# Scratch tiles for the low half of V in the GLA chunk scan: how many there are and how token tiles index them

A Trainium2 kernel in Tile, reviewed for correctness before it was run.

## The reference

~~~python
import math
import jax, jax.numpy as jnp
from jax import lax
import numpy as np
D_MODEL = 1024
BATCH = 1
SEQ = 2048
DEPTH = 1
CHUNK = 64
N_MIXERS = 4
EPS = 1e-6
GLA_HEADS = 4
GLA_DK = (D_MODEL // 2) // GLA_HEADS
GLA_DV = D_MODEL // GLA_HEADS
GLA_GATE_RANK = 16
GLA_TAU = 16.0
GLA_IN = 2 * GLA_HEADS * GLA_DK + 2 * GLA_HEADS * GLA_DV + GLA_GATE_RANK
POOL_WINDOWS = (2, 4, 8, 16)
POOL_GROUPS = len(POOL_WINDOWS)
POOL_GW = D_MODEL // POOL_GROUPS
SSD_DINNER = 2 * D_MODEL
SSD_HEADDIM = 64
SSD_HEADS = SSD_DINNER // SSD_HEADDIM
SSD_GROUPS = 4
SSD_HPG = SSD_HEADS // SSD_GROUPS
SSD_STATE = 128
SSD_CONV = 4
SSD_CONV_DIM = SSD_DINNER + 2 * SSD_GROUPS * SSD_STATE
SSD_IN = SSD_DINNER + SSD_CONV_DIM + SSD_HEADS
SB_HEADS = 16
SB_HEADDIM = D_MODEL // SB_HEADS
SB_QBLOCK = 128
FFN_DIM = 2816
FFN_CONV = 3
kernel_name = 'hybrid_chunk_causal_encoder'
def rms_normalize(x):
    xf = x.astype(jnp.float32)
    y = xf * lax.rsqrt(jnp.mean(xf * xf, axis=-1, keepdims=True) + EPS)
    return y.astype(x.dtype)
def rmsnorm(x, w):
    return rms_normalize(x) * w
def causal_dwconv(u, w, b):
    K = w.shape[0]
    L = u.shape[1]
    up = jnp.pad(u, ((0, 0), (K - 1, 0), (0, 0)))
    out = up[:, K - 1:K - 1 + L] * w[K - 1] + b
    for k in range(K - 1):
        out = out + up[:, k:k + L] * w[k]
    return out
def to_chunks(a):
    b_, l_ = a.shape[:2]
    return jnp.moveaxis(a.reshape(b_, l_ // CHUNK, CHUNK, *a.shape[2:]), 1, 0)
def from_chunks(a):
    a = jnp.moveaxis(a, 0, 1)
    return a.reshape(a.shape[0], a.shape[1] * a.shape[2], *a.shape[3:])
def gla_mixer(h, w_in, w_gate2, b_gate, norm_w, w_out):
    b_, l_, _ = h.shape
    hk, hv = GLA_HEADS * GLA_DK, GLA_HEADS * GLA_DV
    proj = h @ w_in
    q, k, v, r, glr = jnp.split(proj, [hk, 2 * hk, 2 * hk + hv, 2 * hk + 2 * hv], axis=-1)
    q = q.reshape(b_, l_, GLA_HEADS, GLA_DK).astype(jnp.float32) * (GLA_DK ** -0.5)
    k = k.reshape(b_, l_, GLA_HEADS, GLA_DK).astype(jnp.float32)
    v = v.reshape(b_, l_, GLA_HEADS, GLA_DV).astype(jnp.float32)
    log_a = jax.nn.log_sigmoid((glr @ w_gate2 + b_gate).astype(jnp.float32)) / GLA_TAU
    log_a = log_a.reshape(b_, l_, GLA_HEADS, GLA_DK)
    qc, kc, vc, lac = to_chunks(q), to_chunks(k), to_chunks(v), to_chunks(log_a)
    g = jnp.cumsum(lac, axis=2)
    g_end = g[:, :, -1]
    k_dec = kc * jnp.exp(g_end[:, :, None] - g)
    def body(state, inp):
        q_c, kd_c, v_c, ge_c = inp
        state = state * jnp.exp(ge_c)[..., None] + jnp.einsum('bshk,bshv->bhkv', kd_c, v_c)
        o = jnp.einsum('bqhk,bhkv->bqhv', q_c, state)
        return state, o
    s0 = jnp.zeros((b_, GLA_HEADS, GLA_DK, GLA_DV), jnp.float32)
    _, o = lax.scan(body, s0, (qc, k_dec, vc, g_end))
    o = rms_normalize(from_chunks(o)).reshape(b_, l_, hv) * norm_w
    o = o.astype(h.dtype) * jax.nn.silu(r)
    return o @ w_out
def pool_mixer(h, w_grp, b_grp, scale):
    b_, l_, d_ = h.shape
    hf = h.astype(jnp.float32)
    cs = jnp.concatenate([jnp.zeros((b_, 1, d_), jnp.float32), jnp.cumsum(hf, axis=1)], axis=1)
    t1 = jnp.arange(1, l_ + 1, dtype=jnp.float32)
    outs = []
    for gi, win in enumerate(POOL_WINDOWS):
        sl = slice(gi * POOL_GW, (gi + 1) * POOL_GW)
        c = cs[..., sl]
        lower = jnp.concatenate([jnp.zeros((b_, win - 1, POOL_GW), jnp.float32), c[:, :l_ + 1 - win]], axis=1)
        mean = (c[:, 1:] - lower) / jnp.minimum(t1, float(win))[None, :, None]
        dlt = (mean - hf[..., sl]).astype(h.dtype)
        outs.append(dlt @ w_grp[gi] + b_grp[gi])
    return jnp.concatenate(outs, axis=-1) * scale
def ssd_mixer(h, w_in, conv_w, conv_b, dt_bias, a_log, d_skip, norm_w, w_out):
    b_, l_, _ = h.shape
    G, HG, P, N = SSD_GROUPS, SSD_HPG, SSD_HEADDIM, SSD_STATE
    proj = h @ w_in
    z, xbc, dt = jnp.split(proj, [SSD_DINNER, SSD_DINNER + SSD_CONV_DIM], axis=-1)
    xbc = jax.nn.silu(causal_dwconv(xbc, conv_w, conv_b))
    xs, bm, cm = jnp.split(xbc, [SSD_DINNER, SSD_DINNER + G * N], axis=-1)
    xs = xs.reshape(b_, l_, G, HG, P)
    bm = bm.reshape(b_, l_, G, N)
    cm = cm.reshape(b_, l_, G, N)
    dt = jax.nn.softplus((dt + dt_bias).astype(jnp.float32)).reshape(b_, l_, G, HG)
    a_h = -jnp.exp(a_log.astype(jnp.float32)).reshape(G, HG)
    causal = jnp.tril(jnp.ones((CHUNK, CHUNK), bool))
    def body(state, inp):
        x_c, b_c, c_c, dt_c = inp
        acs = jnp.cumsum(dt_c * a_h, axis=1)
        seg = acs[:, :, None] - acs[:, None, :]
        lmat = jnp.exp(jnp.where(causal[None, :, :, None, None], seg, -jnp.inf))
        xdt = x_c * dt_c[..., None]
        cb = jnp.einsum('btgn,bsgn->btsg', c_c, b_c)
        y = jnp.einsum('btsg,btsgh,bsghp->btghp', cb, lmat, xdt)
        y = y + jnp.einsum('btgn,bghpn,btgh->btghp', c_c, state, jnp.exp(acs))
        decay_end = jnp.exp(acs[:, -1:] - acs)
        state = state * jnp.exp(acs[:, -1])[..., None, None] + jnp.einsum('bsgn,bsgh,bsghp->bghpn', b_c, decay_end, xdt)
        return state, y
    s0 = jnp.zeros((b_, G, HG, P, N), jnp.float32)
    _, ys = lax.scan(body, s0, (to_chunks(xs), to_chunks(bm), to_chunks(cm), to_chunks(dt)))
    y = from_chunks(ys) + d_skip.reshape(G, HG)[..., None] * xs
    y = y.reshape(b_, l_, SSD_DINNER) * jax.nn.silu(z)
    y = rms_normalize(y.reshape(b_, l_, G, SSD_DINNER // G)).reshape(b_, l_, SSD_DINNER) * norm_w
    return y.astype(h.dtype) @ w_out
def sb_mixer(h, w_qkv, w_out):
    b_, l_, _ = h.shape
    q, k, v = jnp.split(h @ w_qkv, 3, axis=-1)
    q = q.reshape(b_, l_, SB_HEADS, SB_HEADDIM).transpose(0, 2, 1, 3) * (SB_HEADDIM ** -0.5)
    k = k.reshape(b_, l_, SB_HEADS, SB_HEADDIM).transpose(0, 2, 1, 3)
    v = v.reshape(b_, l_, SB_HEADS, SB_HEADDIM).transpose(0, 2, 1, 3)
    nb = l_ // SB_QBLOCK
    qb = jnp.moveaxis(q.reshape(b_, SB_HEADS, nb, SB_QBLOCK, SB_HEADDIM), 2, 0)
    starts = jnp.arange(nb, dtype=jnp.int32) * SB_QBLOCK
    key_pos = jnp.arange(l_, dtype=jnp.int32)
    def block(inp):
        q_i, start = inp
        zt = jnp.einsum('bhqd,bhkd->bhqk', q_i, k).astype(jnp.float32)
        qpos = start + jnp.arange(SB_QBLOCK, dtype=jnp.int32)
        mask = key_pos[None, :] < qpos[:, None]
        log_1mb = jnp.where(mask, jax.nn.log_sigmoid(-zt), 0.0)
        rc = lax.cumsum(log_1mb, axis=3, reverse=True)
        surv = jnp.concatenate([rc[..., 1:], jnp.zeros_like(rc[..., :1])], axis=-1)
        att = jnp.where(mask, jnp.exp(jax.nn.log_sigmoid(zt) + surv), 0.0)
        return jnp.einsum('bhqk,bhkd->bhqd', att.astype(v.dtype), v)
    o = lax.map(block, (qb, starts))
    o = jnp.moveaxis(o, 0, 2).reshape(b_, SB_HEADS, l_, SB_HEADDIM)
    o = o.transpose(0, 2, 1, 3).reshape(b_, l_, D_MODEL)
    return o @ w_out
def conv_ffn(h, w_up, conv_w, conv_b, w_down):
    u = causal_dwconv(h @ w_up, conv_w, conv_b)
    g, val = jnp.split(u, 2, axis=-1)
    return (jax.nn.silu(g) * val) @ w_down
def setup_inputs(seed: int = 0) -> dict:
    key = jax.random.key(seed)
    ks = list(jax.random.split(key, 40))
    f32 = jnp.float32
    def nrm(i, shape, scale):
        return jax.random.normal(ks[i], shape, f32) * scale
    n_a = len(range(0, DEPTH, N_MIXERS))
    n_b = len(range(1, DEPTH, N_MIXERS))
    n_c = len(range(2, DEPTH, N_MIXERS))
    n_d = len(range(3, DEPTH, N_MIXERS))
    dt0 = jnp.exp(jax.random.uniform(ks[20], (n_c, SSD_HEADS), f32) * (math.log(0.1) - math.log(0.001)) + math.log(0.001))
    return {
        'x': nrm(0, (BATCH, SEQ, D_MODEL), 1.0),
        'mix_norm_w': 1.0 + nrm(1, (DEPTH, D_MODEL), 0.02),
        'ffn_norm_w': 1.0 + nrm(2, (DEPTH, D_MODEL), 0.02),
        'final_norm_w': 1.0 + nrm(3, (D_MODEL,), 0.02),
        'gla_w_in': nrm(4, (n_a, D_MODEL, GLA_IN), D_MODEL ** -0.5),
        'gla_w_gate2': nrm(5, (n_a, GLA_GATE_RANK, GLA_HEADS * GLA_DK), GLA_GATE_RANK ** -0.5),
        'gla_b_gate': nrm(6, (n_a, GLA_HEADS * GLA_DK), 0.1),
        'gla_norm_w': 1.0 + nrm(7, (n_a, GLA_HEADS * GLA_DV), 0.02),
        'gla_w_out': nrm(8, (n_a, GLA_HEADS * GLA_DV, D_MODEL), (GLA_HEADS * GLA_DV) ** -0.5),
        'pool_w': nrm(9, (n_b, POOL_GROUPS, POOL_GW, POOL_GW), POOL_GW ** -0.5),
        'pool_b': nrm(10, (n_b, POOL_GROUPS, POOL_GW), 0.02),
        'pool_scale': 1.0 + nrm(11, (n_b, D_MODEL), 0.02),
        'ssd_w_in': nrm(12, (n_c, D_MODEL, SSD_IN), D_MODEL ** -0.5),
        'ssd_conv_w': nrm(13, (n_c, SSD_CONV, SSD_CONV_DIM), SSD_CONV ** -0.5),
        'ssd_conv_b': nrm(14, (n_c, SSD_CONV_DIM), 0.02),
        'ssd_dt_bias': dt0 + jnp.log(-jnp.expm1(-dt0)),
        'ssd_a_log': jnp.log(jax.random.uniform(ks[15], (n_c, SSD_HEADS), f32, 1.0, 16.0)),
        'ssd_d': 1.0 + nrm(16, (n_c, SSD_HEADS), 0.02),
        'ssd_norm_w': 1.0 + nrm(17, (n_c, SSD_DINNER), 0.02),
        'ssd_w_out': nrm(18, (n_c, SSD_DINNER, D_MODEL), SSD_DINNER ** -0.5),
        'sb_w_qkv': nrm(19, (n_d, D_MODEL, 3 * D_MODEL), D_MODEL ** -0.5),
        'sb_w_out': nrm(21, (n_d, D_MODEL, D_MODEL), D_MODEL ** -0.5),
        'ffn_w_up': nrm(22, (DEPTH, D_MODEL, 2 * FFN_DIM), D_MODEL ** -0.5),
        'ffn_conv_w': nrm(23, (DEPTH, FFN_CONV, 2 * FFN_DIM), FFN_CONV ** -0.5),
        'ffn_conv_b': nrm(24, (DEPTH, 2 * FFN_DIM), 0.02),
        'ffn_w_down': nrm(25, (DEPTH, FFN_DIM, D_MODEL), FFN_DIM ** -0.5),
    }
def reference(x, mix_norm_w, ffn_norm_w, final_norm_w,
              gla_w_in, gla_w_gate2, gla_b_gate, gla_norm_w, gla_w_out,
              pool_w, pool_b, pool_scale,
              ssd_w_in, ssd_conv_w, ssd_conv_b, ssd_dt_bias, ssd_a_log, ssd_d, ssd_norm_w, ssd_w_out,
              sb_w_qkv, sb_w_out,
              ffn_w_up, ffn_conv_w, ffn_conv_b, ffn_w_down):
    for i in range(DEPTH):
        m, j = i % N_MIXERS, i // N_MIXERS
        h = rmsnorm(x, mix_norm_w[i])
        if m == 0:
            y = gla_mixer(h, gla_w_in[j], gla_w_gate2[j], gla_b_gate[j], gla_norm_w[j], gla_w_out[j])
        elif m == 1:
            y = pool_mixer(h, pool_w[j], pool_b[j], pool_scale[j])
        elif m == 2:
            y = ssd_mixer(h, ssd_w_in[j], ssd_conv_w[j], ssd_conv_b[j], ssd_dt_bias[j], ssd_a_log[j],
                          ssd_d[j], ssd_norm_w[j], ssd_w_out[j])
        else:
            y = sb_mixer(h, sb_w_qkv[j], sb_w_out[j])
        x = x + y.astype(x.dtype)
        h = rmsnorm(x, ffn_norm_w[i])
        x = x + conv_ffn(h, ffn_w_up[i], ffn_conv_w[i], ffn_conv_b[i], ffn_w_down[i]).astype(x.dtype)
    return rmsnorm(x, final_norm_w)
_drawn_inputs = setup_inputs
def setup_inputs(seed=0):
    import zlib
    import numpy as np
    out = dict(_drawn_inputs(seed))
    spreads = {}
    factors = {'ffn_norm_w': 4.098, 'final_norm_w': 3.001, 'gla_norm_w': 5.053, 'ffn_conv_b': 4.27}
    for name, (base, spread) in spreads.items():
        noise = np.random.default_rng([zlib.crc32(name.encode()), seed]).standard_normal(out[name].shape)
        drawn = base * np.exp(spread * noise) if base else spread * noise
        out[name] = __import__('jax').numpy.asarray(drawn.astype(out[name].dtype))
    for name, factor in factors.items():
        out[name] = (out[name] * factor).astype(out[name].dtype)
    return out
~~~

## The kernel before

This version deadlocked:

~~~text
DeadlockException: Deadlock detected!
Tile u_0_1_2802 (needed by I-3098, InstTensorCopy from kernel.py::507) is waiting for a slot of tag 'u' of pool 'sp' (bufs=2); all of that tag's slots are held by u_0_0_2794, u_0_22_2795.
Tile nw_mix1_5088 (needed by I-5089, InstDMACopy from kernel.py::216) is waiting for a slot of tag 'nw' of pool 'sp' (bufs=1); all of that tag's slots are held by nw_ffn0_2355.
Tile x1_1_0_8075 (needed by I-8076, InstDMACopy from kernel.py::260) is waiting for a slot of tag 'x1' of pool 'sp' (bufs=4); all of that tag's slots are held by x1_0_0_92, x1_0_1_96, x1_0_2_102, x1_0_3_104.
Tile kk_0_3_2_712 (needed by I-714, InstTensorCopy from kernel.py::429) is waiting for a slot of tag 'kk' of pool 'sp' (bufs=2); all of that tag's slots are held by kk_0_3_0_659, kk_0_3_1_673.
Tile vv_0_3_2_713 (needed by I-716, InstTensorCopy from kernel.py::431) is waiting for a slot of tag 'vv' of pool 'sp' (bufs=2); all of that tag's slots are held by vv_0_3_0_660, vv_0_3_1_674.
Tile rs_0_0_0_896 (needed by I-897, InstActivation from kernel.py::397) is waiting for a slot of tag 'rs' of pool 'sp' (bufs=4); all of that tag's slots are held by rs_0_3_0_265, rs_0_3_1_334, rs_0_3_2_394, rs_0_3_3_444.
[cut]
~~~

~~~python
import heapq
import itertools
from contextlib import ExitStack
import concourse.bass as bass
import concourse.tile as tile
from concourse import mybir
from concourse.masks import make_identity
from concourse._compat import with_exitstack
F32 = mybir.dt.float32
F32R = mybir.dt.float32r
BF16 = mybir.dt.bfloat16
AF = mybir.ActivationFunctionType
ALU = mybir.AluOpType
P = 128
EPS = 1e-6
def f32(ap):
    return ap.bitcast(F32)
@with_exitstack
def hybrid_kernel(
    ctx: ExitStack,
    tc: tile.TileContext,
    x: bass.AP,
    mix_norm_w: bass.AP,
    ffn_norm_w: bass.AP,
    final_norm_w: bass.AP,
    w_in: bass.AP,
    w_gate2: bass.AP,
    b_gate: bass.AP,
    gla_norm_w: bass.AP,
    w_out: bass.AP,
    w_up: bass.AP,
    conv_w: bass.AP,
    conv_b: bass.AP,
    w_down: bass.AP,
    out: bass.AP,
):
    nc = tc.nc
    x = x[0]
    out = out[0]
    w_in, w_gate2, gla_norm_w, w_out = w_in[0], w_gate2[0], gla_norm_w[0], w_out[0]
    w_up, conv_w, conv_b, w_down = w_up[0], conv_w[0], conv_b[0], w_down[0]
    S, D = x.shape
    F = w_down.shape[0]
    H, DK, DV, RANK = 4, 128, 256, 16
    CH = 64
    T = 512
    NB = S // T
    NT = T // P
    KT = D // P
    NF = F // P
    NCH = T // CH
    QSCALE = float(DK) ** -0.5
    ITAU = 1.0 / 16.0
    GRP = 2
    HEADS = [3, 0, 1, 2]
    HG = HEADS[0]
    WB = 24
    AB = 8
    RB = 3
    PACE = 1.4
    WX = 1
    DLY = 4.5
    NLY = 5.5
    TB1 = 11.0
    FD0 = 38
    FDS = 5.0
    KVA = 2
    ALY = 6.0
    TA0 = 1.5
    TB0 = 4.0
    TB2 = 2.5
    AF0 = 6
    cst = ctx.enter_context(tc.tile_pool(name="cst", bufs=1))
    hp = ctx.enter_context(tc.tile_pool(name="hp", bufs=1))
    wp = ctx.enter_context(tc.tile_pool(name="wp", bufs=1))
    sp = ctx.enter_context(tc.tile_pool(name="sp", bufs=1))
    ps = ctx.enter_context(tc.tile_pool(name="ps", bufs=4, space=bass.MemoryType.PSUM))
    def mm_ps(name):
        return ps.tile([P, 512], F32, tag="mm", name=name, bufs=4)
    def aux_ps(name):
        return ps.tile([P, 512], F32, tag="aux", name=name, bufs=4)
    ident = cst.tile([P, P], F32, name="ident")
    make_identity(nc, ident)
    neghalf = cst.tile([P, 1], F32, name="neghalf")
    nc.gpsimd.memset(neghalf, -0.5)
    later = cst.tile([P, P], F32R, name="later")
    IW = 2 * NCH - 2
    inchunk = cst.tile([P, IW], F32R, name="inchunk")
    def masks():
        later_f = sp.tile([P, 512], F32, tag="t2k", name="later_f", bufs=4)
        nc.gpsimd.memset(later_f[:, :P], 1.0)
        nc.gpsimd.affine_select(
            out=later_f[:, :P], in_=later_f[:, :P], compare_op=ALU.is_gt, fill=0.0,
            base=0, pattern=[[-1, P]], channel_multiplier=1,
        )
        nc.gpsimd.memset(later_f[CH:P, 0:CH], 0.0)
        nc.vector.tensor_copy(later, later_f[:, :P])
        ind_f = sp.tile([P, 512], F32, tag="t2k", name="ind_f", bufs=4)
        nc.gpsimd.memset(ind_f[:, :IW], 0.0)
        nc.gpsimd.memset(ind_f[0:CH, NCH - 2:NCH - 1], 1.0)
        nc.gpsimd.memset(ind_f[CH:P, NCH - 1:NCH], 1.0)
        nc.vector.tensor_copy(inchunk, ind_f[:, :IW])
    cw = cst.tile([P, 4, 2 * NF], F32, name="cw")
    nwT = cst.tile([P, KT], F32, name="nwT")
    def vectors():
        rows = sp.tile([P, 512], F32, tag="t2k", name="rows", bufs=4)
        for k in range(3):
            nc.sync.dma_start(rows[:2 * NF, k * P:(k + 1) * P], conv_w[k].rearrange("(f p) -> f p", p=P))
        nc.sync.dma_start(rows[:2 * NF, 3 * P:4 * P], conv_b.rearrange("(f p) -> f p", p=P))
        rows2 = sp.tile([P, 512], F32, tag="t2k", name="rows2", bufs=4)
        nc.sync.dma_start(rows2[:KT, :P], gla_norm_w.rearrange("(f p) -> f p", p=P))
        pt = aux_ps("pt_c")
        for k in range(4):
            nc.tensor.transpose(pt[:, k * 2 * NF:(k + 1) * 2 * NF], rows[:2 * NF, k * P:(k + 1) * P], ident[:2 * NF, :2 * NF])
        nc.vector.tensor_copy(cw.rearrange("p a b -> p (a b)"), pt[:, :8 * NF])
        pt = aux_ps("pt_n")
        nc.tensor.transpose(pt[:, :KT], rows2[:KT, :P], ident[:KT, :KT])
        nc.vector.tensor_copy(nwT, pt[:, :KT])
    w2s = cst.tile([P, 512], F32R, name="w2s")
    def gate_weights():
        w2raw = sp.tile([P, 512], F32, tag="t2k", name="w2raw", bufs=4)
        nc.gpsimd.memset(w2raw[32:64, :], 0.0)
        for i in range(3):
            nc.sync.dma_start(w2raw[i * RANK:(i + 1) * RANK, :], w_gate2)
        for i in range(2):
            nc.sync.dma_start(w2raw[64 + i:65 + i, :], b_gate)
        nc.vector.tensor_copy(w2s[0:66, :], w2raw[0:66, :])
        for r in (slice(32, 64), slice(64, 66)):
            nc.vector.tensor_sub(w2s[r, :], w2raw[r, :], f32(w2s[r, :]))
        nc.vector.tensor_copy(w2s[64:65, :], w2raw[64:65, :])
    state = [cst.tile([P, DV], F32, name=f"state{h}") for h in range(H)]
    halo = cst.tile([P, 2 * NF, 2], F32, name="halo")
    gstk = cst.tile([P, T], F32R, name="gstk")
    qhi = cst.tile([P, NT, 3 * CH], F32R, name="qhi")
    qlo = cst.tile([P, NT, 3 * CH], F32R, name="qlo")
    vlz = [cst.tile([P, 2, DV], F32R, name=f"vlz{i}") for i in range(2)]
    def fills():
        for t in vlz:
            nc.gpsimd.memset(f32(t[CH:P, 0, :]), 0.0)
            nc.gpsimd.memset(f32(t[0:CH, 1, :]), 0.0)
        for h in range(H):
            nc.gpsimd.memset(state[h], 0.0)
        nc.gpsimd.memset(halo, 0.0)
        nc.gpsimd.memset(f32(gstk[32:64, :]), 0.0)
        nc.gpsimd.memset(f32(gstk[64:66, :]), 1.0)
        nc.gpsimd.memset(f32(qhi[:, :, CH:2 * CH]), 0.0)
        nc.gpsimd.memset(f32(qlo[:, :, CH:2 * CH]), 0.0)
    def split(hi, lo, src, scale=None):
        if scale is None:
            nc.scalar.copy(hi, src)
            nc.vector.tensor_sub(lo, src, f32(hi))
        else:
            nc.scalar.activation(hi, src, AF.Copy, scale=scale)
            nc.vector.scalar_tensor_tensor(lo, src, scale, f32(hi), op0=ALU.mult, op1=ALU.subtract)
    class Weights:
        def __init__(self):
            self.specs, self.raws, self.out = [], {}, {}
            self.emitted, self.loaded, self.freed, self.credit = 0, 0, 0, 0.0
            self.first, self.count = {}, {}
        def add(self, key, loads, width=512):
            self.first[key] = 2 * len(self.specs)
            self.count[key] = 2 * len(loads)
            for i, (ds, scales) in enumerate(loads):
                self.specs.append((f"{key}_{i}", ds, scales, width))
        def load(self):
            if self.loaded < len(self.specs):
                n, ds, _, _ = self.specs[self.loaded]
                raw = wp.tile([P, 2, 512], F32, tag="raw", name=f"raw_{n}", bufs=RB)
                for view, src in ds:
                    nc.sync.dma_start(view(raw), src)
                self.raws[self.loaded] = raw
                self.loaded += 1
        def emit(self):
            i = self.emitted
            n, _, scales, w = self.specs[i // 2]
            while self.loaded <= i // 2:
                self.load()
            raw = self.raws[i // 2]
            hi = wp.tile([P, 512], F32R, tag="w", name=f"wh_{n}_{i % 2}", bufs=WB)
            lo = wp.tile([P, 512], F32R, tag="w", name=f"wl_{n}_{i % 2}", bufs=WB)
            split(hi[:, :w], lo[:, :w], raw[:, i % 2, :w], None if scales is None else scales[i % 2])
            self.out[i] = (hi, lo)
            self.emitted += 1
            if i % 2 == 1:
                del self.raws[i // 2]
                while self.loaded < self.emitted // 2 + RB:
                    if self.loaded >= len(self.specs):
                        break
                    self.load()
        def get(self, key, j=None):
            f, n = self.first[key], self.count[key]
            j = n - 1 if j is None else j
            while self.emitted <= f + j:
                self.emit()
            return self.out[f + j]
        def free(self, n=1):
            self.freed += n
        def pace(self, us):
            self.credit = min(self.credit + us / PACE, 1.5)
            while self.credit >= 1 and self.emitted < 2 * len(self.specs) and 2 * (self.emitted - self.freed) + 2 + WX <= WB:
                self.credit -= 1
                self.emit()
    W = Weights()
    def rstd_of(src, n, name, junk=None):
        if junk is None:
            junk = sp.tile([P, 1024], BF16, tag="t2k", name=f"junk_{name}", bufs=4)
        ssq = sp.tile([P, 1], F32, tag="ssq", name=f"ssq_{name}", bufs=4)
        nc.scalar.activation(junk[:, :n], src, AF.Square, accum_out=ssq)
        var = sp.tile([P, 1], F32, tag="var", name=f"var_{name}", bufs=4)
        nc.vector.tensor_scalar(var, ssq, 1.0 / n, EPS, op0=ALU.mult, op1=ALU.add)
        rstd = sp.tile([P, 1], F32, tag="rstd", name=f"rstd_{name}", bufs=4)
        nc.gpsimd.tensor_tensor(rstd, var, neghalf, op=ALU.pow)
        return rstd
    def norm_weight(w, name):
        nw = sp.tile([P, D], F32, tag="nw", name=f"nw_{name}", bufs=1)
        nc.sync.dma_start(nw, w.partition_broadcast(P))
        return nw
    def transpose_split(src, hi, lo, tt, name):
        for g in range(KT // 4):
            pt = aux_ps(f"pt_{name}_{g}")
            for j in range(4):
                kt = 4 * g + j
                nc.tensor.transpose(pt[:, j * P:(j + 1) * P], src[:, kt * P:(kt + 1) * P], ident)
            pv = pt.rearrange("p (a b) -> p a b", b=P)
            sl = (slice(None), slice(4 * g, 4 * g + 4), slice(tt * P, (tt + 1) * P))
            split(hi[sl], lo[sl], pv)
        ready.add(name)
    seq = itertools.count()
    clock = {"now": 0.0, "busy": False}
    delayed = []
    def later_do(us, fn):
        heapq.heappush(delayed, (clock["now"] + us, next(seq), fn))
        if us <= 0:
            adv(0)
    def adv(us):
        clock["now"] += us
        if clock["busy"]:
            return
        clock["busy"] = True
        W.pace(us)
        while delayed and delayed[0][0] <= clock["now"]:
            heapq.heappop(delayed)[-1]()
        clock["busy"] = False
    ready = set()
    def need(*what):
        while not ready.issuperset(what):
            heapq.heappop(delayed)[-1]()
    def mm3(ps_ap, n, pairs, used=None):
        for i, ((ah, al), (bh, bl)) in enumerate(pairs):
            nc.tensor.matmul(ps_ap, ah, bl, start=(i == 0), stop=False)
            nc.tensor.matmul(ps_ap, al, bh, start=False, stop=False)
            nc.tensor.matmul(ps_ap, ah, bh, start=False, stop=(i == n - 1))
            if used is not None:
                used(i)
            adv(3 * 0.216 * ps_ap.free_size() / 512)
    def big(name):
        return hp.tile([P, KT, T], F32R, tag="big", name=name, bufs=4)
    def load_x(b, tt, tag="x"):
        xt = sp.tile([P, D], F32, tag=tag, name=f"{tag}_{b}_{tt}", bufs=2 if tag == "x" else NT)
        nc.sync.dma_start(xt, x[b * T + tt * P:b * T + (tt + 1) * P, :])
        return xt
    def phase_a(b, tt, hT, nw, xt, h, us):
        rstd = rstd_of(xt, D, f"a{b}_{tt}", h if h is not xt else None)
        nc.vector.scalar_tensor_tensor(h, xt, rstd, nw, op0=ALU.mult, op1=ALU.mult)
        later_do(us, lambda: transpose_split(h, hT[0], hT[1], tt, f"a{b}_{tt}"))
    gate = {}
    def gate_rows(b, tt, pr):
        gr = sp.tile([P, RANK], F32R, tag="gr", name=f"gr_{b}_{tt}", bufs=2)
        gs = sp.tile([P, 3, RANK], F32, tag="gs", name=f"gs_{b}_{tt}", bufs=2)
        g = pr[:, DV:DV + RANK]
        nc.scalar.copy(gr, g)
        nc.vector.tensor_copy(gs[:, 0, :], f32(gr))
        nc.vector.tensor_copy(gs[:, 2, :], f32(gr))
        nc.vector.tensor_sub(gs[:, 1, :], g, f32(gr))
        later_do(2.0, lambda: gate_x(b, tt, gs))
    def gate_x(b, tt, gs):
        if tt == 0:
            gate["pt"] = aux_ps(f"pt_g{b}")
        pt = gate["pt"]
        nc.tensor.transpose(pt[:3 * RANK, tt * P:(tt + 1) * P], gs.rearrange("p a b -> p (a b)"), ident)
        if tt == NT - 1:
            nc.scalar.copy(gstk[0:3 * RANK, :], pt[:3 * RANK, :])
            ready.add(f"g{b}")
    def phase_b2(b, t0, t1, t2):
        dec = sp.tile([P, H, NCH], F32, tag="dec", name=f"dec_{b}")
        E2 = [sp.tile([P, 2, H * DK], F32, tag="x", name=f"E_{b}_{i}", bufs=2) for i in range(NT // 2)]
        E = [E2[tt // 2][:, tt % 2, :] for tt in range(NT)]
        es, pzs, L, pges = [], [], [], []
        def softplus():
            need(f"g{b}")
            for tt in range(NT):
                pz = aux_ps(f"pz_{b}_{tt}")
                nc.tensor.matmul(pz, gstk[0:66, tt * P:(tt + 1) * P], w2s[0:66, :], start=True, stop=True)
                e = sp.tile([P, 512], F32, tag="t2k", name=f"e_{b}_{tt}", bufs=4)
                nc.scalar.activation(e, pz, AF.Abs)
                nc.scalar.activation(e, e, AF.Exp, scale=-1.0)
                es.append(e)
                pzs.append(pz)
            for tt in range(NT):
                nc.scalar.activation(es[tt], es[tt], AF.Ln, bias=1.0)
                nc.vector.scalar_tensor_tensor(es[tt], pzs[tt], 0.0, es[tt], op0=ALU.min, op1=ALU.subtract)
            for tt in range(2):
                halves(tt)
        def halves(tt):
            lh = hp.tile([P, T], F32R, tag="oa", name=f"lh_{b}_{tt}", bufs=AB)
            ll = hp.tile([P, T], F32R, tag="oa", name=f"ll_{b}_{tt}", bufs=AB)
            split(lh, ll, es[tt])
            L.append((lh, ll))
        def sums(tt):
            if tt + 2 < NT:
                halves(tt + 2)
            pd = mm_ps(f"pd_{b}_{tt}")
            for i in range(2):
                nc.tensor.matmul(pd, later, L[tt][1 - i], start=(i == 0), stop=(i == 1))
            if tt == 0:
                pges.append(aux_ps(f"pge_{b}"))
            ind = inchunk[:, NCH - 2 - 2 * tt:2 * NCH - 2 - 2 * tt]
            for i in range(2):
                nc.tensor.matmul(pges[0][:NCH, :], ind, L[tt][1 - i], start=(tt == 0 and i == 0), stop=(tt == NT - 1 and i == 1))
            nc.scalar.activation(E[tt], pd, AF.Exp, scale=ITAU)
        def ends():
            dc = sp.tile([P, 512], F32, tag="t2k", name=f"dc_{b}", bufs=4)
            nc.scalar.activation(dc[:NCH, :], pges[0][:NCH, :], AF.Exp, scale=ITAU)
            later_do(1.5, lambda: decs(dc))
        def decs(dc):
            pt = aux_ps(f"pdec_{b}")
            for h in range(H):
                nc.tensor.transpose(pt[:, h * NCH:(h + 1) * NCH], dc[:NCH, h * DK:(h + 1) * DK], ident[:NCH, :NCH])
            nc.vector.tensor_copy(dec.rearrange("p a b -> p (a b)"), pt[:, :H * NCH])
            for r in gate["raw"]:
                nc.scalar.activation(r, r, AF.Silu)
            gate["open"] = True
            ready.add(f"gates{b}")
        later_do(t0, softplus)
        for tt in range(NT):
            later_do(t0 + t1 + t2 * tt, lambda tt=tt: sums(tt))
        later_do(t0 + t1 + t2 * NT, ends)
        return E, dec
    wv = w_in.rearrange("(kt p) c -> p kt c", p=P)
    OQ, OK_, OV, OR = 0, H * DK, 2 * H * DK, 2 * H * DK + H * DV
    wov = w_out.rearrange("(vt p) c -> p vt c", p=P)
    wuv = w_up.rearrange("(kt p) c -> p kt c", p=P)
    def part(a, b, w):
        return lambda raw: raw[:, :, a:b] if w is None else raw.rearrange("p a b -> p (a b)").rearrange("p (a b) -> p a b", b=w)[:, a:b, :]
    def add_r(b, h):
        c = OR + h * DV
        if h == HG:
            W.add(f"r{b}_{h}", [([(part(0, DV + RANK, None), wv[:, 2 * g:2 * g + 2, c:c + DV + RANK])], None) for g in range(KT // 2)], DV + RANK)
            return
        W.add(f"r{b}_{h}", [([(part(0, 4, DV), wv[:, 4 * g:4 * g + 4, c:c + DV])], None) for g in range(KT // 4)])
    def add_qkv(b, h):
        cols = ((OQ + h * DK, 0, DK), (OK_ + h * DK, DK, 2 * DK), (OV + h * DV, 2 * DK, 2 * DK + DV))
        W.add(f"q{b}_{h}", [
            ([(part(o, e, None), wv[:, 2 * g:2 * g + 2, c:c + e - o]) for c, o, e in cols], None) for g in range(KT // 2)
        ])
    def add_o(b, dh):
        W.add(f"o{b}_{dh}", [
            (
                [(part(0, 512, None), wov[:, 2 * g:2 * g + 2, dh * 512:(dh + 1) * 512])],
                [nwT[:, 2 * g + j:2 * g + j + 1] for j in range(2)],
            ) for g in range(KT // 2)
        ])
    def add_u(b, f):
        W.add(f"u{b}_{f}", [([(part(0, KT, P), wuv[:, :, c * P:(c + 1) * P])], None) for c in (f, NF + f)])
    def add_d(b, f):
        W.add(f"d{b}_{f}", [([(part(0, 512, None), w_down[f * P:(f + 1) * P, :].rearrange("p (a c) -> p a c", a=2))], None)])
    def w_r(b, h, kt):
        if h == HG:
            hi, lo = W.get(f"r{b}_{h}", kt)
            return hi[:, :DV + RANK], lo[:, :DV + RANK]
        hi, lo = W.get(f"r{b}_{h}", kt // 2)
        o = (kt % 2) * DV
        return hi[:, o:o + DV], lo[:, o:o + DV]
    def w_q(b, h, kt, a, e):
        hi, lo = W.get(f"q{b}_{h}", kt)
        return hi[:, a:e], lo[:, a:e]
    def w_u(b, f, i, kt):
        hi, lo = W.get(f"u{b}_{f}", 2 * i + kt // 4)
        o = (kt % 4) * P
        return hi[:, o:o + P], lo[:, o:o + P]
    def hs(hT, kt, sl):
        return hT[0][:, kt, sl], hT[1][:, kt, sl]
    def comp_r_tile(b, h, hT, tt, rs):
        pr = mm_ps(f"pr_{b}_{h}_{tt}")
        ts = slice(tt * P, (tt + 1) * P)
        need(f"a{b}_{tt}")
        n = DV + (RANK if h == HG else 0)
        every = 1 if h == HG else 2
        mm3(pr[:, :n], KT, ((hs(hT, kt, ts), w_r(b, h, kt)) for kt in range(KT)), lambda i: W.free() if tt == NT - 1 and (i + 1) % every == 0 else None)
        if h == HG:
            gate_rows(b, tt, pr)
        r = sp.tile([P, DV], F32, tag="rs", name=f"rs_{b}_{h}_{tt}", bufs=4)
        if not gate["open"]:
            nc.scalar.copy(r, pr[:, :DV])
            gate["raw"].append(r)
        else:
            nc.scalar.activation(r, pr[:, :DV], AF.Silu)
        rs.append(r)
    def comp_q(b, h, hT):
        pq = mm_ps(f"pq_{b}_{h}")
        mm3(pq, KT, ((w_q(b, h, kt, 0, DK), hs(hT, kt, slice(0, T))) for kt in range(KT)))
        pv = pq.rearrange("p (a c s) -> p a c s", c=2, s=CH)
        for c in range(2):
            sl = (slice(None), slice(None), slice(2 * c * CH, (2 * c + 1) * CH))
            nc.scalar.activation(qhi[sl], pv[:, :, c, :], AF.Copy, scale=QSCALE)
            nc.vector.scalar_tensor_tensor(qlo[sl], pv[:, :, c, :], QSCALE, f32(qhi[sl]), op0=ALU.mult, op1=ALU.subtract)
    def comp_kv(b, h, hT, E, dec, rs, oT):
        N = DK + DV
        pps = []
        def product(tt):
            pp = mm_ps(f"pkv_{b}_{h}_{tt}")
            ts = slice(tt * P, (tt + 1) * P)
            mm3(pp[:, :N], KT, ((hs(hT, kt, ts), w_q(b, h, kt, DK, 512)) for kt in range(KT)), lambda i: W.free() if tt == NT - 1 else None)
            pps.append(pp)
        ahead = KVA if h == HG and b == 0 else 1
        for tt in range(NT):
            n = f"{b}_{h}_{tt}"
            while len(pps) < max(ahead, tt + 1):
                product(len(pps))
            pp = pps[tt]
            need(f"gates{b}")
            kd = sp.tile([P, DK], F32, tag="kd", name=f"kd_{n}", bufs=2)
            nc.vector.tensor_mul(kd, pp[:, :DK], E[tt][:, h * DK:(h + 1) * DK])
            kk = sp.tile([P, 2, DK], F32R, tag="kk", name=f"kk_{n}", bufs=2)
            vv = sp.tile([P, 2, DV], F32R, tag="vv", name=f"vv_{n}", bufs=2)
            vl = vlz[tt % 2]
            for c in range(2):
                own, oth = slice(c * CH, (c + 1) * CH), slice((1 - c) * CH, (2 - c) * CH)
                nc.scalar.copy(kk[own, c, :], kd[own, :])
                nc.vector.tensor_sub(kk[oth, c, :], kd[own, :], f32(kk[own, c, :]))
                nc.scalar.copy(vv[own, c, :], pp[own, DK:N])
                nc.scalar.copy(vv[oth, c, :], pp[own, DK:N])
                nc.vector.tensor_sub(vl[own, c, :], pp[own, DK:N], f32(vv[own, c, :]))
            later_do(DLY, lambda tt=tt, n=n, kk=kk, vv=vv, vl=vl: scan_k(b, h, tt, n, kk, vv, vl, dec, rs, oT))
    def scan_k(b, h, tt, n, kk, vv, vl, dec, rs, oT):
        S_ = []
        for c in range(2):
            pk = aux_ps(f"pk_{n}_{c}")
            nc.tensor.matmul(pk[:, :DV], kk[:, c, :], vl[:, c, :], start=True, stop=False)
            nc.tensor.matmul(pk[:, :DV], kk[:, c, :], vv[:, c, :], start=False, stop=True)
            adv(0.216)
            ci = 2 * tt + c
            nc.vector.scalar_tensor_tensor(state[h], state[h], dec[:, h, ci:ci + 1], pk[:, :DV], op0=ALU.mult, op1=ALU.add)
            sh = sp.tile([P, DV], F32R, tag="sh", name=f"sh_{n}_{c}", bufs=3)
            sl = sp.tile([P, DV], F32R, tag="sl", name=f"sl_{n}_{c}", bufs=3)
            split(sh, sl, state[h])
            S_.append((sh, sl))
        later_do(DLY, lambda: scan_o(b, h, tt, n, S_, rs, oT))
    def scan_o(b, h, tt, n, S_, rs, oT):
        po = aux_ps(f"po_{n}")
        pairs = [((qhi[:, tt, c * CH:c * CH + P], qlo[:, tt, c * CH:c * CH + P]), S_[c]) for c in range(2)]
        mm3(po[:, :DV], 2, pairs)
        og = sp.tile([P, DV], F32, tag="og", name=f"og_{n}", bufs=2)
        rstd = rstd_of(po[:, :DV], DV, f"o{n}", og)
        nc.vector.scalar_tensor_tensor(og, po[:, :DV], rstd, rs[tt], op0=ALU.mult, op1=ALU.mult)
        later_do(DLY, lambda: scan_x(b, h, tt, n, og, oT))
    def scan_x(b, h, tt, n, og, oT):
        pt = aux_ps(f"px_{n}")
        for j in range(2):
            nc.tensor.transpose(pt[:, j * P:(j + 1) * P], og[:, j * P:(j + 1) * P], ident)
        sl = (slice(None), slice(2 * h, 2 * h + 2), slice(tt * P, (tt + 1) * P))
        split(oT[0][sl], oT[1][sl], pt[:, :DV].rearrange("p (a b) -> p a b", b=P))
        ready.add(f"x{n}")
    def phase_d(b, oT):
        h2T = (big(f"h2Th_{b}"), big(f"h2Tl_{b}"))
        nw = norm_weight(ffn_norm_w, f"ffn{b}")
        x1 = []
        for dh in range(2):
            for tt in range(NT):
                n = f"{b}_{dh}_{tt}"
                if dh == 0:
                    x1.append(load_x(b, tt, "x1") if b > 0 else x0[tt])
                py = mm_ps(f"py_{n}")
                need(*(f"x{b}_{h}_{tt}" for h in range(H)))
                ts = slice(tt * P, (tt + 1) * P)
                mm3(py, KT, (((oT[0][:, vt, ts], oT[1][:, vt, ts]), W.get(f"o{b}_{dh}", vt)) for vt in range(KT)), lambda i, tt=tt: W.free() if tt == NT - 1 else None)
                sl = slice(dh * 512, (dh + 1) * 512)
                nc.vector.tensor_add(x1[tt][:, sl], x1[tt][:, sl], py)
                if dh == 1:
                    h2 = sp.tile([P, D], F32, tag="x", name=f"h2_{b}_{tt}", bufs=2)
                    rstd = rstd_of(x1[tt], D, f"d{b}_{tt}", h2)
                    nc.vector.scalar_tensor_tensor(h2, x1[tt], rstd, nw, op0=ALU.mult, op1=ALU.mult)
                    later_do(NLY, lambda tt=tt, h2=h2: transpose_split(h2, h2T[0], h2T[1], tt, f"d{b}_{tt}"))
        return x1, h2T
    def comp_u(b, fs, h2T, parts=1, evacs=1):
        n, work, out_ = T // parts, {}, {}
        for f in fs:
            pus = [mm_ps(f"pu_{b}_{c}") for c in (f, NF + f)]
            aT = (hp.tile([P, T], F32R, tag="oa", name=f"ah_{b}_{f}", bufs=AB), hp.tile([P, T], F32R, tag="oa", name=f"al_{b}_{f}", bufs=AB))
            us = [sp.tile([P, T + 2], F32, tag="u", name=f"u_{b}_{c}", bufs=2) for c in (f, NF + f)]
            ts_ = [sp.tile([P, T], F32, tag="t2k", name=f"t_{b}_{c}", bufs=4) for c in (f, NF + f)]
            work[f], out_[f] = (pus, us, ts_, aT), aT
        for p in range(parts):
            need(*(f"d{b}_{tt}" for tt in range(p * NT // parts, (p + 1) * NT // parts)))
            for f in fs:
                for i in range(2):
                    ts = slice(p * n, (p + 1) * n)
                    mm3(work[f][0][i][:, ts], KT, ((w_u(b, f, i, kt), hs(h2T, kt, ts)) for kt in range(KT)), lambda j, p=p: W.free() if p == parts - 1 and j % 4 == 3 else None)
                if (p + 1) * evacs % parts == 0:
                    e = (p + 1) * evacs // parts - 1
                    conv(b, f, *work[f], e * T // evacs, (e + 1) * T // evacs)
        return out_
    def conv(b, f, pus, us, ts_, aT, a, e):
        for i, c in enumerate((f, NF + f)):
            pu, u, t = pus[i], us[i], ts_[i]
            if a == 0:
                nc.gpsimd.tensor_copy(u[:, 0:2], halo[:, c, :])
            nc.scalar.copy(u[:, 2 + a:2 + e], pu[:, a:e])
            nc.scalar.activation(t[:, a:e], pu[:, a:e], AF.Identity, scale=cw[:, 2, c:c + 1], bias=cw[:, 3, c:c + 1])
            if e == T:
                nc.gpsimd.tensor_copy(halo[:, c, :], u[:, T:T + 2])
            for k in range(2):
                nc.vector.scalar_tensor_tensor(t[:, a:e], u[:, k + a:k + e], cw[:, k, c:c + 1], t[:, a:e], op0=ALU.mult, op1=ALU.add)
            if i == 0:
                nc.scalar.activation(t[:, a:e], t[:, a:e], AF.Silu)
        g, v = ts_[0][:, a:e], ts_[1][:, a:e]
        nc.vector.tensor_mul(g, g, v)
        split(aT[0][:, a:e], aT[1][:, a:e], g)
    def comp_d(b, fs, aT, x1, bank=aux_ps):
        for tt in range(NT):
            for dh in range(2):
                py = bank(f"pd_{b}_{fs[0]}_{dh}_{tt}")
                ts = slice(tt * P, (tt + 1) * P)
                mm3(py, len(fs), (((aT[f][0][:, ts], aT[f][1][:, ts]), W.get(f"d{b}_{f}", dh)) for f in fs), lambda i, tt=tt: W.free() if tt == NT - 1 else None)
                sl = slice(dh * 512, (dh + 1) * 512)
                nc.vector.tensor_add(x1[tt][:, sl], x1[tt][:, sl], py)
    def final_tile(b, tt, x1, nw):
        n = 2 if b + 1 == NB and tt + 1 == NT else 1
        sls = [slice(i * D // n, (i + 1) * D // n) for i in range(n)]
        x = x1[tt]
        junk = sp.tile([P, 1024], BF16, tag="t2k", name=f"junk_{b}_{tt}", bufs=4)
        ssq = sp.tile([P, 2], F32, tag="ssq2", name=f"ssqf_{b}_{tt}", bufs=2)
        for i, sl in enumerate(sls):
            nc.scalar.activation(junk[:, sl], x[:, sl], AF.Square, accum_out=ssq[:, i:i + 1])
        var = sp.tile([P, 1], F32, tag="var", name=f"varf_{b}_{tt}", bufs=4)
        if n == 2:
            nc.vector.tensor_add(ssq[:, 0:1], ssq[:, 0:1], ssq[:, 1:2])
        nc.vector.tensor_scalar(var, ssq[:, 0:1], 1.0 / D, EPS, op0=ALU.mult, op1=ALU.add)
        rstd = sp.tile([P, 1], F32, tag="rstd", name=f"rstdf_{b}_{tt}", bufs=4)
        nc.gpsimd.tensor_tensor(rstd, var, neghalf, op=ALU.pow)
        for sl in sls:
            nc.vector.scalar_tensor_tensor(x[:, sl], x[:, sl], rstd, nw[:, sl], op0=ALU.mult, op1=ALU.mult)
            nc.scalar.dma_start(out[b * T + tt * P:b * T + (tt + 1) * P, sl], x[:, sl])
    groups = [list(range(i, min(i + GRP, NF))) for i in range(0, NF, GRP)]
    for b in range(NB):
        for h in HEADS:
            if h != HG or b == 0:
                add_r(b, h)
            if h == HG and b > 0:
                for d in groups[-1]:
                    add_d(b - 1, d)
            add_qkv(b, h)
        for dh in range(2):
            add_o(b, dh)
        add_u(b, 0)
        for g, fs in enumerate(groups):
            for f in fs:
                if f + 1 < NF:
                    add_u(b, f + 1)
                if f == fs[0] and g > 0:
                    for d in groups[g - 1]:
                        add_d(b, d)
        if b + 1 < NB:
            add_r(b + 1, HG)
        else:
            for d in groups[-1]:
                add_d(b, d)
    x0 = [load_x(0, 0, "x1")]
    nw = norm_weight(mix_norm_w, "mix0")
    x0.append(load_x(0, 1, "x1"))
    W.load()
    W.load()
    x0 += [load_x(0, tt, "x1") for tt in range(2, NT)]
    W.load()
    gate.update(open=False, raw=[])
    hT = (big("hTh_0"), big("hTl_0"))
    rs = []
    for tt in range(NT):
        if tt == 1:
            gate_weights()
            masks()
            fills()
        h = sp.tile([P, D], F32, tag="x", name=f"h_0_{tt}", bufs=2)
        phase_a(0, tt, hT, nw, x0[tt], h, 0)
        if tt > 0:
            comp_r_tile(0, HG, hT, tt - 1, rs)
    comp_r_tile(0, HG, hT, NT - 1, rs)
    vectors()
    E, dec = phase_b2(0, TA0, TB1, 2.5)
    for b in range(NB):
        oT = (big(f"oTh_{b}"), big(f"oTl_{b}"))
        for h in HEADS:
            if h != HG:
                rs = []
            for tt in range(len(rs), NT):
                comp_r_tile(b, h, hT, tt, rs)
            comp_q(b, h, hT)
            comp_kv(b, h, hT, E, dec, rs, oT)
        x1, h2T = phase_d(b, oT)
        pend = None
        for g, fs in enumerate(groups):
            aT = {}
            for f in fs:
                if f not in aT:
                    if f == 0:
                        aT.update(comp_u(b, fs, h2T, 2))
                    elif b + 1 == NB and f + 1 == NF:
                        aT.update(comp_u(b, [f], h2T, 2, 2))
                    else:
                        aT.update(comp_u(b, [f], h2T))
                if b + 1 < NB and NF - AF0 <= f < NF - AF0 + 4:
                    tt = f - (NF - AF0)
                    if tt == 0:
                        hT = (big(f"hTh_{b + 1}"), big(f"hTl_{b + 1}"))
                        nw = norm_weight(mix_norm_w, f"mix{b + 1}")
                    xt = load_x(b + 1, tt)
                    phase_a(b + 1, tt, hT, nw, xt, xt, ALY)
                if f == fs[0] and pend is not None:
                    comp_d(b, *pend, x1)
            pend = (fs, aT)
        if b + 1 < NB:
            gate.update(open=False, raw=[])
            rs = []
            for tt in range(NT):
                comp_r_tile(b + 1, HG, hT, tt, rs)
            E, dec = phase_b2(b + 1, TB0, TB1, TB2)
        comp_d(b, *pend, x1, mm_ps)
        nw = norm_weight(final_norm_w, f"fin{b}")
        for tt in range(NT):
            later_do((FD0 + FDS * tt) if b + 1 < NB else 0, lambda b=b, tt=tt, x1=x1, nw=nw: final_tile(b, tt, x1, nw))
_INS = [
    "x", "mix_norm_w", "ffn_norm_w", "final_norm_w",
    "gla_w_in", "gla_w_gate2", "gla_b_gate", "gla_norm_w", "gla_w_out",
    "ffn_w_up", "ffn_conv_w", "ffn_conv_b", "ffn_w_down",
]
_OUTS = [((1, 2048, 1024), "float32")]
def kernel(**inputs):
    import numpy as _np
    import concourse.bacc as _bacc
    import concourse.tile as _tile
    from concourse import mybir as _mybir
    from concourse.bass_utils import run_bass_kernel_spmd as _run
    nc = _bacc.Bacc("TRN2", target_bir_lowering=False, num_devices=1, dynamic_dma_scratch_size=1024)
    arrays, args = {}, []
    for name in _INS:
        a = _np.ascontiguousarray(inputs[name])
        arrays[f"in_{name}_dram"] = a
        args.append(nc.dram_tensor(f"in_{name}_dram", a.shape, _mybir.dt.from_np(a.dtype), kind="ExternalInput").ap())
    for i, (shape, dtype) in enumerate(_OUTS):
        dt = _mybir.dt.from_np(_np.dtype(dtype))
        args.append(nc.dram_tensor(f"out_{i}_dram", shape, dt, kind="ExternalOutput").ap())
    with _tile.TileContext(nc) as tc:
        hybrid_kernel(tc, *args)
    r = _run(nc, [arrays], core_ids=[0])
    got = tuple(r.results[0][f"out_{i}_dram"] for i in range(len(_OUTS)))
    return got[0]
~~~

## The change

The change gives every 128-token tile of a 512-token block its own pre-zeroed `vlz` scratch for the low half of V. The earlier version alternated between two. With `KVA = 2` the first head runs its KV products ahead, so tile 2 prepares its operands before the delayed `scan_k` of tile 0 has been issued. Separate scratch tiles keep those operands independent and remove the circular wait that the builder reported.

~~~diff
--- before.py
+++ after.py
@@ -132,9 +132,9 @@
     halo = cst.tile([P, 2 * NF, 2], F32, name="halo")
     gstk = cst.tile([P, T], F32R, name="gstk")
     qhi = cst.tile([P, NT, 3 * CH], F32R, name="qhi")
     qlo = cst.tile([P, NT, 3 * CH], F32R, name="qlo")
-    vlz = [cst.tile([P, 2, DV], F32R, name=f"vlz{i}") for i in range(2)]
+    vlz = [cst.tile([P, 2, DV], F32R, name=f"vlz{i}") for i in range(NT)]
     def fills():
         for t in vlz:
             nc.gpsimd.memset(f32(t[CH:P, 0, :]), 0.0)
             nc.gpsimd.memset(f32(t[0:CH, 1, :]), 0.0)
@@ -422,9 +422,9 @@
             kd = sp.tile([P, DK], F32, tag="kd", name=f"kd_{n}", bufs=2)
             nc.vector.tensor_mul(kd, pp[:, :DK], E[tt][:, h * DK:(h + 1) * DK])
             kk = sp.tile([P, 2, DK], F32R, tag="kk", name=f"kk_{n}", bufs=2)
             vv = sp.tile([P, 2, DV], F32R, tag="vv", name=f"vv_{n}", bufs=2)
-            vl = vlz[tt % 2]
+            vl = vlz[tt]
             for c in range(2):
                 own, oth = slice(c * CH, (c + 1) * CH), slice((1 - c) * CH, (2 - c) * CH)
                 nc.scalar.copy(kk[own, c, :], kd[own, :])
                 nc.vector.tensor_sub(kk[oth, c, :], kd[own, :], f32(kk[own, c, :]))
~~~

## The check

The check is the build for the chip, then a run in the instruction-level simulator with its race detector on. The run must end, and the outputs must be finite and agree with the reference within bounds. The ways it can end:

A. it passes
B. a data race: two accesses to the same memory (SBUF, PSUM or DRAM) that nothing orders, a PSUM bank conflict among them
C. a semaphore race: a wait that different increments can meet, or an increment or clear that is not ordered with a wait and can change what the wait sees
D. deadlock or hang: instructions wait on each other for ever, whether the build finds the cycle, the simulator stops, or the run times out
E. NaN or inf turns up in an output or on the way
F. wrong values: finite, but they differ from the reference by more than the check allows
G. a read of memory that was never written or still holds another tile's data, or an access out of bounds
H. the build refuses the kernel: no space, an operand or instruction that the hardware rules do not allow, or a check of the builder such as low-precision accumulation
I. the chip stops the program with an error

## The review, before the run

**The old cycle.** For `h == HG` in block 0, `ahead` is 2, so tiles 0 and 1 prepare at one clock time t. Both push `scan_k` at t + 4.5. `product(2)` advances 8 × 3 × 0.216 × 384/512 = 3.89, so tile 2's `kk`, `vv` and `vl` writes come before `scan_k` of tile 0 in program order.

With `vlz[tt % 2]`, tile 0's matmul read the `vlz[0]` that tile 2 writes. That write reads `vv_0_3_2`, which waits for the slot of `vv_0_3_0`, and that slot is held until tile 0's matmul. This is a true cycle. `vl = vlz[tt]` breaks it: tile 0's matmul now depends only on tile 0's writes, so `kk_0_3_0` and `vv_0_3_0` can be released. The other waits shown (`rs`, `x1`, `nw`, `u`) are plausibly downstream.

**Further slot waits in that head.**
- `scan_k` 0, 1 and 2 are all issued inside `product(3)`, before `scan_o` 0. They need six `sh` tiles against `bufs=3`.
- `sh` for tile 1, c=1 waits for `scan_o` 0. Tile 2's state updates wait behind that split.
- Only `pk` 2_0 and 2_1 then stay held in `aux`. Two of its four slots remain for `po_0` and `po_1`, so `scan_o` 0 proceeds and frees `sh`. No cycle found.
- `mm` needs four banks for `pkv` 0 to 3 and has four.

**Reuse across heads.** `vlz[tt]` is rewritten a whole head later, after its `scan_k`. `qhi` and `qlo` are rewritten about 15 us of model clock after the last `kk`, and `scan_o` is issued about 9 us after it. Safe.

**Zero halves.** `fills()` iterates over `vlz`, so the two new tiles get both memsets. The untouched halves are initialised. Shapes and dtypes do not change.

**PSUM.** Four `mm` and four `aux` banks fill all eight. The change does not touch them.

**SBUF space.** Each `vlz` tile is 2 × 256 × 4 = 2048 bytes per partition, so the change adds 4096. Slots are rounded to 32 bytes, and all four pools live for the whole kernel.

- `cst`: ident 512, neghalf 32, later 512, inchunk 64, cw 704, nwT 32, w2s 2048, state 4096, halo 352, gstk 2048, qhi and qlo 6144, vlz 8192. Total 24736.
- `hp`: big 4 × 16384, oa 8 × 2048. Total 81920.
- `wp`: raw 3 × 4096, w 24 × 2048. Total 61440.
- `sp`: t2k 8192, ssq/var/rstd 384, nw 4096, x 8192, x1 16384, gr 128, gs 384, dec 128, rs 4096, kd 1024, kk 2048, vv 4096, sh 3072, sl 3072, og 2048, u 2 × 2080, ssq2 64. Total 61568.

The sum is 229664 bytes per partition. The Trainium skill's page "SBUF — State Buffer" gives 224 KiB active on trn2, which is 229376, with descriptor scratch taken out of it. `dynamic_dma_scratch_size=1024` shrinks that scratch; if it is 1024 bytes per partition, 228352 remain.

The new total is 1312 over that limit, and 288 over the whole active partition. Without the 32-byte rounding it is still 229196, above 228352. If each `dec_{b}` counts as its own tag, add 384. The earlier version needed 225568 and fitted with 2784 to spare, less than the 4096 added here. No other tag was reduced to pay for it.

**Numerics.** The hi/lo split arithmetic is unchanged. The change gives no cause for NaN or drift.

**Least trusted place.** `vlz = [cst.tile([P, 2, DV], F32R, name=f"vlz{i}") for i in range(NT)]`, for its bytes. The remaining doubt is the exact capacity the builder enforces, and whether a deadlock further on would be reported instead.

Chances: A 6%, B 1%, C 1%, D 7%, E 1%, F 2%, G 1%, H 80%, I 1%.

Forecast: H

## The result

The version was refused by the build.

~~~text
ValueError: Not enough space for pool "sp" with 60.125 kb per partition, max_allocated=0 in MemoryType.SB. There was 58.6875 kb per partition left
  Pool allocated at kernel.py:76
  line 653, in kernel: hybrid_kernel(tc, *args)
~~~

## The repair

A later version passed the same check. Against the failing version:

~~~diff
--- before.py
+++ after.py
@@ -133,11 +133,7 @@
     gstk = cst.tile([P, T], F32R, name="gstk")
     qhi = cst.tile([P, NT, 3 * CH], F32R, name="qhi")
     qlo = cst.tile([P, NT, 3 * CH], F32R, name="qlo")
-    vlz = [cst.tile([P, 2, DV], F32R, name=f"vlz{i}") for i in range(NT)]
     def fills():
-        for t in vlz:
-            nc.gpsimd.memset(f32(t[CH:P, 0, :]), 0.0)
-            nc.gpsimd.memset(f32(t[0:CH, 1, :]), 0.0)
         for h in range(H):
             nc.gpsimd.memset(state[h], 0.0)
         nc.gpsimd.memset(halo, 0.0)
@@ -423,9 +419,10 @@
             nc.vector.tensor_mul(kd, pp[:, :DK], E[tt][:, h * DK:(h + 1) * DK])
             kk = sp.tile([P, 2, DK], F32R, tag="kk", name=f"kk_{n}", bufs=2)
             vv = sp.tile([P, 2, DV], F32R, tag="vv", name=f"vv_{n}", bufs=2)
-            vl = vlz[tt]
+            vl = sp.tile([P, 2, DV], F32R, tag="vl", name=f"vl_{n}", bufs=2)
             for c in range(2):
                 own, oth = slice(c * CH, (c + 1) * CH), slice((1 - c) * CH, (2 - c) * CH)
+                nc.gpsimd.memset(f32(vl[oth, c, :]), 0.0)
                 nc.scalar.copy(kk[own, c, :], kd[own, :])
                 nc.vector.tensor_sub(kk[oth, c, :], kd[own, :], f32(kk[own, c, :]))
                 nc.scalar.copy(vv[own, c, :], pp[own, DK:N])
~~~

## Which parts matter

Each of these was run through the same check:

- only the part of the repair at lines 426 to 429 (from `vl = vlz[tt]`) of the failing version: was refused by the build, as before

## Why

**The fault** is the new count in one declaration:

`vlz = [cst.tile([P, 2, DV], F32R, name=f"vlz{i}") for i in range(NT)]`

Each of these tiles takes 2 × 256 × 4 = 2048 bytes per partition. `range(2)` reserved 4096 bytes in `cst`, while `range(NT)` with `NT = 4` reserves 8192. No other tile was reduced in exchange.

**How the message comes about.** `cst`, `hp`, `wp` and `sp` are all entered for the whole kernel, so their sizes add up. `sp` is the last SBUF pool and takes what remains, so it is the pool the message names, although the change did not enlarge it.

- `sp` needs 60.125 KiB, which is 61568 bytes. The tags in the code sum to exactly that.
- 58.6875 KiB, or 60096 bytes, were left. The shortfall is 1472 bytes.
- The change added 4096. With the two old tiles, 64192 bytes would have been left, and `sp` would have fitted with 2624 to spare. This agrees with the earlier version having got as far as a deadlock report.

Padding to 32 bytes costs about 468 bytes by the same sum, which is less than the shortfall, so it is not the cause.

**The repair.** It deletes the `vlz` declaration and its two memsets in `fills()`. In their place it puts `vl = sp.tile([P, 2, DV], F32R, tag="vl", name=f"vl_{n}", bufs=2)` and a memset of the opposite half on each trip. `cst` shrinks by 8192, so 68288 bytes are left. `sp` grows by 4096 to 65664. The margin is again 2624.

Deleting the declaration is what frees the space. The run of the `vl` part alone agrees with this sum: the persistent tiles stay declared, `sp` would need 65664 against 60096, and the build still refused it. Deleting the declaration without the `vl` part would leave `vlz[tt]` naming nothing (not run).

The memset inside the loop does not concern space. A new tile from a rotating tag may not rely on zeros that an earlier tile wrote, and `scan_k` multiplies the whole of `vl[:, c, :]`, so the half that `tensor_sub` does not write must be zeroed each time.

**The earlier deadlock.** The repair must also avoid it, and it does so properly. In code order of the first head:

- Tiles 0 and 1 prepare their operands.
- `product(2)` advances the clock by 3.89, less than `DLY = 4.5`.
- Tile 2 prepares its operands.
- Only then is tile 0's `scan_k` issued.

With two fixed tiles, tile 2's `tensor_sub` was the last write into `vlz[0]` before tile 0's matmul read it. That write needed `vv_0_3_2`, which waited for a slot held by `vv_0_3_0` and `vv_0_3_1`. `vv_0_3_0` could not be released until the next matmul of the same `scan_k`, which reads it and accumulates onto the result of that one, had run. With `vl` as a rotating tile, tile 0's matmul reads `vl_0_3_0` and does not depend on tile 2. Tile 2 merely waits for a slot that will come free. So the repair removes the sharing at the old memory cost; it does not merely silence the space check.

**Not settled.** The failing build stopped at pool reservation, so no run shows whether four fixed tiles would have cleared the deadlock, given the space. The exact capacity is also not printed: the code's sums for the other pools plus 60096 give 228192 bytes, and what accounts for the rest of 224 KiB is not shown.

## On a chip

The build refused the kernel, so no program reached a chip. The limit is not only a checker's caution: by the code's sums the four pools, padded, need 229664 bytes per partition, 288 more than the 224 KiB that the Trainium skill's page "SBUF — State Buffer" gives as active on trn2. The unpadded bytes alone would fit that figure, but not with descriptor scratch taken out of it.

## The review in hindsight

The forecast was right. The deciding step was adding every tag of all four pools and setting the 4096 new bytes against the room left: "fitted with 2784 to spare, less than the 4096 added here". Its total for `sp`, 61568, is exactly the 60.125 KiB of the message.

The capacity was slightly off. It took 228352 as the limit and predicted 1312 over, while the message gives 1472, so the true spare of the earlier version was 2624. The review did mark that limit as conditional.

The hedge "If each `dec_{b}` counts as its own tag, add 384" was needless, because the code passes `tag="dec"`.

Its trace of the old cycle agrees with the repair, which gives each trip its own `vl` tile; whether four fixed tiles would have cleared it was never tested.

## What to carry to other kernels

When a change raises a tile count or `bufs` to break a dependence, add up every pool that is live at the same time and compare the added bytes with the spare room. The message may name the last pool entered, although an earlier pool grew. A persistent scratch tile shared by trips that overlap can sometimes become a rotating tag at the same memory cost; check that whatever the fixed tile kept, such as zeroed halves, is written again on each trip, and that the new tag's slots can be released.
